# A change to a kernel

A Trainium2 kernel in raw Bass. Each change is traced through the code before it is run; then its result is given, and at the end why.

## The inputs

From the reference program:

~~~python
D_MODEL = 1024
BATCH = 1
SEQ = 512
DEPTH = 2
CHUNK = 64
Q_BLOCK = 128
DSA_Q_BLOCK = 64
ROPE_THETA = 10000.0
HEAD_DIM = 64
LN_EPS = 1e-5
DIFF_HEADS = 4
DIFF_V_DIM = 2 * HEAD_DIM
DSA_HEADS = 8
IDX_HEADS = 4
DSA_TOPK_MAX = 256
IDX_W_SCALE = (IDX_HEADS * HEAD_DIM) ** -0.5
FOX_HEADS = 8
N_BRANCH = 3
BRANCH_WIDTH = 512
N_EXPERTS = 32
N_GROUPS = 4
EXPERTS_PER_GROUP = N_EXPERTS // N_GROUPS
TOP_K = 2
D_EXPERT = 512
MOE_BLOCK = 128
DEEPNORM_ALPHA = (2 * DEPTH) ** 0.25
DEEPNORM_BETA = (8 * DEPTH) ** -0.25
DIFF_QK_WIDTH = DIFF_HEADS * 2 * HEAD_DIM
DIFF_V_WIDTH = DIFF_HEADS * DIFF_V_DIM
DSA_WIDTH = DSA_HEADS * HEAD_DIM
IDX_Q_WIDTH = IDX_HEADS * HEAD_DIM
FOX_WIDTH = FOX_HEADS * HEAD_DIM
IN_SPLITS = (DIFF_QK_WIDTH, DIFF_QK_WIDTH, DIFF_V_WIDTH,
             DSA_WIDTH, DSA_WIDTH, DSA_WIDTH,
             IDX_Q_WIDTH, HEAD_DIM, IDX_HEADS,
             FOX_WIDTH, FOX_WIDTH, FOX_WIDTH, FOX_HEADS,
             N_BRANCH * D_MODEL)
def setup_inputs(seed: int = 0) -> dict:
    key = jax.random.key(seed)
    ks = jax.random.split(key, 20)
    def nrm(k, shape, scale):
        return jax.random.normal(k, shape, jnp.float32) * scale
    x = nrm(ks[0], (BATCH, SEQ, D_MODEL), 1.0)
    offset = jax.random.randint(ks[1], (BATCH, 1), 0, SEQ, dtype=jnp.int32)
    positions = offset + jnp.arange(SEQ, dtype=jnp.int32)[None, :]
    return {
        'x': x,
        'positions': positions,
        'ln_in_g': 1.0 + nrm(ks[2], (D_MODEL,), 0.02),
        'ln_in_b': nrm(ks[3], (D_MODEL,), 0.02),
        'w_in': nrm(ks[4], (DEPTH, D_MODEL, IN_WIDTH), D_MODEL ** -0.5),
        'b_forget': 3.0 + nrm(ks[5], (DEPTH, FOX_HEADS), 0.5),
        'diff_lam': nrm(ks[6], (DEPTH, 4, HEAD_DIM), 0.1),
        'diff_norm_g': 1.0 + nrm(ks[7], (DEPTH, DIFF_V_DIM), 0.02),
        'w_br': nrm(ks[8], (DEPTH, N_BRANCH, BRANCH_WIDTH, D_MODEL),
                    BRANCH_WIDTH ** -0.5 * DEEPNORM_BETA),
        'w_o': nrm(ks[9], (DEPTH, D_MODEL, D_MODEL), D_MODEL ** -0.5 * DEEPNORM_BETA),
        'ln1_g': 1.0 + nrm(ks[10], (DEPTH, D_MODEL), 0.02),
        'ln1_b': nrm(ks[11], (DEPTH, D_MODEL), 0.02),
        'w_router': nrm(ks[12], (D_MODEL, N_EXPERTS), D_MODEL ** -0.5),
        'b_router': nrm(ks[13], (N_EXPERTS,), 0.01),
        'w_gate': nrm(ks[14], (DEPTH, N_EXPERTS, D_MODEL, D_EXPERT), D_MODEL ** -0.5),
        'w_up': nrm(ks[15], (DEPTH, N_EXPERTS, D_MODEL, D_EXPERT), D_MODEL ** -0.5),
        'w_down': nrm(ks[16], (DEPTH, N_EXPERTS, D_EXPERT, D_MODEL),
                      D_EXPERT ** -0.5 * DEEPNORM_BETA),
        'ln2_g': 1.0 + nrm(ks[17], (DEPTH, D_MODEL), 0.02),
        'ln2_b': nrm(ks[18], (DEPTH, D_MODEL), 0.02),
    }
def setup_inputs(seed=0):
    import zlib
    import numpy as np
    out = dict(_drawn_inputs(seed))
    spreads = {}
    factors = {'diff_norm_g': 3.552}
    for name, (base, spread) in spreads.items():
        noise = np.random.default_rng([zlib.crc32(name.encode()), seed]).standard_normal(out[name].shape)
        drawn = base * np.exp(spread * noise) if base else spread * noise
        out[name] = __import__('jax').numpy.asarray(drawn.astype(out[name].dtype))
    for name, factor in factors.items():
        out[name] = (out[name] * factor).astype(out[name].dtype)
    return out
~~~

## The kernel

This version passes the check below. Parts that the changes do not touch are left out, as marked.

~~~python
import math
from contextlib import ExitStack
import numpy as np
import concourse.bass as bass
from concourse import mybir
ALU = mybir.AluOpType
ACT = mybir.ActivationFunctionType
AX = mybir.AxisListType
F32 = mybir.dt.float32
BF16 = mybir.dt.bfloat16
I32 = mybir.dt.int32
F32R = mybir.dt.float32r
U32 = mybir.dt.uint32
P = 128
T = 512
NT = T // P
D = 1024
KD = D // P
# ... lines 19 to 27 left out
NEXP = 32
# ... lines 29 to 32 left out
BW = 512
KB = BW // P
# ... lines 35 to 38 left out
BRANCHES = ("f", "d", "s")
WBR = dict(d=0, s=1, f=2)
PAIRS = 4
NSTEP = PAIRS * NT
Q_ORDER = (0, 3, 1, 2)
CAP = 64
NOV = (2 * T - 1) // CAP
OVQ = (T - 1) // CAP
NBLK = NEXP + NOV
EPT = 8
NTURN = NEXP // EPT
RING = 4
MRING = 3
XRING = RING + 4
PIECE = 4096
# ... lines 54 to 60 left out
    def __init__(self, book, name, sem, turns=NTURN):
        self.book, self.sem, self.turns = book, sem, turns
# ... lines 63 to 66 left out
    def tick(self, key=None, by=1):
        s = self.book.scope
        self.n[s] += by
        if key is not None:
            self.marks[key] = (s, self.n[s])
        return by
# ... lines 73 to 86 left out
    def at(self, key, l=0, i=NTURN - 1):
        s, n = self.marks.get(key, ("pre", 0))
        return self.value(s, n, l, i)
# ... lines 90 to 104 left out
        self.read = read
def trunk(nc, book, ins, out):
# ... lines 107 to 109 left out
    C = CAP
    h_rows = nc.dram_tensor("h_rows", [T, D], F32).ap()
    y_halves = nc.dram_tensor("y_halves", [2 * T * 2, D // 2], F32).ap()
    with ExitStack() as ctx:
        def sb(name, shape, dt=F32):
            return ctx.enter_context(nc.sbuf_tensor(name, shape, dt))
        def signal(name, turns=NTURN):
            return Signal(book, name, ctx.enter_context(nc.semaphore(name)), turns)
        ps = ctx.enter_context(nc.psum_tensor("ps", [P, 8, 512], F32))
        bank = [Bank(book, b, ps[:, b, :], ctx.enter_context(nc.semaphore(f"bank{b}_full")),
                     ctx.enter_context(nc.semaphore(f"bank{b}_read"))) for b in range(8)]
        h = sb("h", [P, NT, D])
        with nc.sbuf_tensor("xslot", [P, 2, PIECE], F32) as xslot:
            pass
        hT_hi, hT_lo = sb("hT_hi", [P, KD, T], F32R), sb("hT_lo", [P, KD, T], F32R)
        with nc.sbuf_tensor("wslot", [P, PIECE], F32) as wslot:
            pass
        w_hi, w_lo = sb("w_hi", [P, 2, UNIT], F32R), sb("w_lo", [P, 2, UNIT], F32R)
# ... lines 128 to 134 left out
        c0 = P + C + NEXP
        half_less = cf[:, c0 + 3:c0 + 4]
        place = cf[:, c0 + 4:c0 + 4 + 2 * NT].rearrange("p (k t) -> p k t", k=2)
        inv_freq, sign_half, m_half = cf[:, c0:c0 + 1], cf[:, c0 + 1:c0 + 2], cf[:, c0 + 2:c0 + 3]
# ... lines 139 to 141 left out
        WRW = KD * NEXP + P - NEXP
        wr_hi, wr_lo = sb("wr_hi", [P, WRW], F32R), sb("wr_lo", [P, WRW], F32R)
        br = sb("br", [P, NEXP])
        b_f = sb("b_f", [P, 1])
        lamw = sb("lamw", [P, 8])
        laminit = sb("laminit", [P, 2])
        norm_g = sb("norm_g", [P, P])
        iw = sb("iw", [P, NT, IDX_H])
        small = sb("small", [P, 36])
# ... lines 151 to 156 stand in the diff
        v = scr[:, 4096:6144].rearrange("p (b t) -> p b t", t=T)
        yT = scr[:, 6144:10240].rearrange("p (b t) -> p b t", t=T)
        iqT = scr[:, 6144:7168].rearrange("p (b t) -> p b t", t=T)
        ikT = scr[:, 7168:7680]
        oT = scr[:, 10240:12288].rearrange("p (b t) -> p b t", t=T)
        pbuf = scr[:, 12288:14336].rearrange("p (n j k) -> p n j k", n=2, j=2)
        z = [scr[:, 12288:12800], scr[:, 12800:13312]]
# ... lines 164 to 170 stand in the diff
        ffx, ffe = scr[0:8, 15360:15872], scr[0:8, 15872:16384]
        lamv = scr[:, 7680:7936].rearrange("p (a d) -> p a d", d=HD)
        score3 = sb("score3", [P, T])
        score = {1: scr[:, 7936:8192], 2: scr[:, 9216:9600], 3: score3[:, :]}
        cT, c_rest = scr[0:8, 10240:10752], scr[0:8, 10752:11264]
        c_part = scr[0:8, 11264:11520].bitcast(BF16)
        c_parts = scr[0:CROWS, 9728:9984].bitcast(BF16)
# ... lines 178 to 183 stand in the diff
        got = [[scr[:, 6144 + (2 * t + k) * 1024:6144 + (2 * t + k + 1) * 1024] for k in range(2)] for t in range(NT)]
        xT = [scr[:, 10240 + n * KD * C:10240 + (n + 1) * KD * C].rearrange("p (k c) -> p k c", c=C) for n in range(2)]
        act_g = [scr[C:2 * C, 11264 + n * DE:11264 + (n + 1) * DE] for n in range(2)]
        hid = [scr[C:2 * C, 12288 + n * DE:12288 + (n + 1) * DE] for n in range(2)]
        hidT = [scr[:, 13312 + n * FE * C:13312 + (n + 1) * FE * C].rearrange("p (k c) -> p k c", c=C) for n in range(2)]
        RT = 14336
# ... lines 190 to 233 left out
        idle = ctx.enter_context(nc.semaphore("idle"))
# ... lines 235 to 258 left out
        lam_prod = signal("lam_prod")
        lam_exp = signal("lam_exp")
        cum_ready = signal("cum_ready")
        keep_ready = signal("keep_ready")
        max_ready = signal("max_ready")
        p_ready = signal("p_ready")
        ssq_ready = signal("ssq_ready")
# ... lines 266 to 271 stand in the diff
        rows_written = signal("rows_written")
        xin_land = [signal(f"xin_land{n}") for n in range(2)]
        y_stored = [signal(f"y_stored{n}") for n in range(2)]
        ysb_free = [signal(f"ysb_free{n}") for n in range(2)]
        got_land = [signal(f"got_land{t}") for t in range(NT)]
        got_used = signal("got_used")
# ... lines 278 to 293 left out
        pieces = ["idx"]
        for b in BRANCHES:
            pieces += [b + "q", b + "k", b + "v", b + "g0", b + "g1", b + "br"]
        pieces += ["wo0", "wo1"]
        in_slot = {name: n % MRING for n, name in enumerate(pieces)}
        slots = [ring[:, s, :] for s in range(RING)]
        slots += [xslot[:, 0, :], xslot[:, 1, :], scr[:, 0:PIECE], wslot[:, :]]
        def cols(slot, k0=KD):
# ... lines 302 to 311 stand in the diff
                return w[:, 2 * q:2 * q + 2, :]
            return w[:, :, q * P:(q + 1) * P]
        def unit_part(part, name, q):
            k, c = raw_unit(name, q).shape[1:]
            return part[:, unit_no[name, q] % 2, 0:k * c].rearrange("p (k c) -> p k c", c=c)
        def unit_end(name, q):
            if name == "idx":
# ... lines 319 to 324 stand in the diff
        def wait_unit_used(eng, name, q, l):
            key = unit_end(name, q)
            if key is None:
                eng.wait_ge(unit_used.sem, unit_used.at((name, q), l))
            else:
# ... lines 330 to 337 stand in the diff
            return (5, 7)[n % 2] if br == "d" else 7
        def pt_bank(br, j):
            return 4 if br == "d" else 4 + j
        def width(t):
            return (t + 1) * P
        def tile_of(n):
            return Q_ORDER[n % NT]
        def tok(t):
            return slice(t * P, (t + 1) * P)
        with nc.Block() as block:
# ... lines 348 to 375 left out
            def _(sp):
# ... lines 377 to 389 left out
                with sp.Fori(0, DEPTH) as l:
                    book.scope = "layer"
                    one = bass.ds(l, 1)
                    def multiplied(key, i=NTURN - 1):
                        b = book.where.get(key, 0)
                        sp.wait_ge(bank[b].full.sem, bank[b].full.at(key, l, i))
                        alone(sp)
                    def released(name):
                        if name in last_reader:
                            multiplied(last_reader[name])
# ... lines 400 to 402 left out
                    for n, name in enumerate(pieces):
                        s = in_slot[name]
# ... lines 405 to 414 left out
                        if n >= MRING:
                            released(pieces[n - MRING])
# ... lines 417 to 423 left out
                        elif name[1:] == "br":
                            parts = [(w_br[one, WBR[name[0]]].rearrange("o (k p) c -> p (o k) c", p=P), cols(s, KB))]
                        elif name[:2] == "wo":
                            r0 = int(name[2]) * BW
                            parts = [(w_o[one, r0:r0 + BW, :].rearrange("o (k p) c -> p (o k) c", p=P), cols(s, KB))]
                        else:
                            c = COL[name] if name in COL else COL["g"] + WBR[name[0]] * D + int(name[2]) * BW
                            parts = [(w_in[one, :, c:c + BW].rearrange("o (k p) c -> p (o k) c", p=P), cols(s))]
# ... lines 432 to 434 left out
                        s, m = expert_slot(n // 3, n % 3), n % 3
                        src = (w_gate, w_up, w_down)[m][one, e].rearrange("o q p c -> p (o q c)")
                        sp.dma_start(slots[s], src).then_inc(land[s].sem, land[s].tick(key, 16))
                    def used(n, i=NTURN - 1):
                        multiplied(("y", n // 3) if n % 3 == 2 else ("gu", n // 3), i)
                    for n in range(XRING):
                        if n == 0:
                            multiplied(("o", "s", NSTEP - 1))
                        elif n == 1:
                            multiplied(("g", "s", KD - 1))
                        elif expert_slot(n // 3, n % 3) < MRING:
                            released([p_ for p_ in pieces if in_slot[p_] == expert_slot(n // 3, n % 3)][-1])
                        elif expert_slot(n // 3, n % 3) == MRING:
                            sp.wait_ge(y_ready.sem, y_ready.at("y", l))
                            alone(sp)
                        else:
                            multiplied("router")
                        expert_piece(n, ("first", n), slice(n // 3, n // 3 + 1))
                    with sp.Fori(0, NTURN - 1) as i:
# ... lines 454 to 459 left out
                    for n in range(3 * EPT - XRING):
# ... lines 461 to 463 left out
                        expert_piece(after, None, slice(e, e + 1))
                    multiplied(("y", EPT - 1))
# ... lines 466 to 469 left out
            def _(pe):
                mm = nc.tensor.matmul
                turn = {"pj": 0}
                def free(b, l=0, i=0):
                    pe.wait_ge(bank[b].read, bank[b].full.now(l, i))
                def filled(ins, b, key):
                    book.where[key] = b
                    ins.then_inc(bank[b].full.sem, bank[b].full.tick(key))
                def in_sbuf(b, key, l=0, i=NTURN - 1):
                    pe.wait_ge(bank[b].read, bank[b].full.at(key, l, i))
                def transpose_tile(key, t, l=0):
                    pe.wait_ge(h_ready.sem, h_ready.at((key, t), l))
                    for half in range(2):
                        b = 2 * (t % 2) + half
                        free(b, l)
# ... lines 485 to 492 left out
                def split_product(out, a, b, first, last):
                    mm(out, a[0], b[1], start=first, stop=False)
                    mm(out, a[1], b[0], start=False, stop=False)
                    return mm(out, a[0], b[0], start=False, stop=last)
                def unit(name, q, l):
                    pe.wait_ge(lo_ready.sem, lo_ready.at((name, q), l))
                    parts = [unit_part(part, name, q) for part in (w_hi, w_lo)]
                    return lambda k, c=slice(None): [part[:, k, c] for part in parts]
                def hT(k, c=slice(None)):
                    return hT_hi[:, k, c], hT_lo[:, k, c]
                def project(key, l, name, q, b=None):
# ... lines 504 to 506 left out
                    w = unit(name, q, l)
                    free(b, l)
                    for k in range(KD):
                        ins = split_product(bank[b].t, w(k), hT(k), k == 0, k == KD - 1)
# ... lines 511 to 514 left out
                def landed(name, l):
                    s = in_slot[name]
                    pe.wait_ge(land[s].sem, land[s].at(name, l))
                def index_logits(l):
                    projected(["iq0", "iq1", "ik"], l, "idx")
                    w = unit("idx", 3, l)
                    b = turn["pj"] % 4
                    turn["pj"] += 1
                    free(b, l)
                    for k in range(KD):
                        ins = split_product(bank[b].t[0:IDX_W - 352, :], w(k), hT(k), k == 0, k == KD - 1)
                    filled(ins, b, "iwff")
                    pe.wait_ge(roped.sem, roped.at("ik", l))
                    for t in range(1, NT):
                        if t == 2:
                            pe.wait_ge(iwT_ready.sem, iwT_ready.at("iwT", l))
                            alone(pe)
                            free(6, l)
# ... lines 533 to 537 left out
                        for hd in range(IDX_H):
                            free(hd, l)
                            rows = slice(HD * (hd % 2), HD * (hd % 2) + HD)
                            ins = mm(bank[hd].t[:, 0:width(t)], iqT[rows, hd // 2, tok(t)],
# ... lines 542 to 544 left out
                def queries_keys_values(br, l):
                    for what in "qk":
                        name = br + what
                        projected([(name, n) for n in range(KB)], l, name)
                    name = br + "v"
                    first = turn["pj"]
                    turn["pj"] += NT
                    for q in range(4):
                        w = unit(name, q, l)
                        for t in range(NT):
                            b = (first + t) % 4
                            if q == 0:
                                free(b, l)
                            for k in range(2):
                                ins = split_product(bank[b].t, hT(2 * q + k, tok(t)), w(k), q + k == 0, q + k == 4)
# ... lines 560 to 563 left out
                def attention(br, l):
                    if br == "f":
                        pe.wait_ge(cum_ready.sem, cum_ready.at("cum", l))
                    else:
                        pe.wait_ge(roped.sem, roped.at((br + "k", KB - 1), l))
                    if br == "s":
                        pe.wait_ge(keep_ready.sem, keep_ready.at("keep", l))
                    for t in range(NT):
                        in_sbuf(book.where[(br + "v", t)], (br + "v", t), l)
                    def scores(n):
# ... lines 574 to 576 left out
                        for j in range(2):
                            free(2 * (n % 2) + j, l)
                        for j in range(2):
                            rows = slice(HD * j, HD * j + HD)
                            mm(bank[2 * (n % 2) + j].t[:, 0:W], qT[rows, p, tok(t)], kT[rows, p, 0:W], start=True,
                               stop=part and br != "f")
                        for j in range(2):
                            b = 2 * (n % 2) + j
                            o = bank[b].t
                            if br == "f":
                                mm(o[:, 0:W], pick[:, 2 * p + j:2 * p + j + 1].to_broadcast([CROWS, P]), c_parts[:, 0:W], start=False, stop=True)
                            if not part:
                                ins = mm(o[:, 0:W], identb, keep[:, (t - 1) * T:(t - 1) * T + W], start=False,
                                         stop=True)
                            else:
                                ins = mm(o[:, t * P:W], identb, causal_mask if br == "f" else chunk_mask,
                                         start=False, stop=True, skip_group_check=True)
                            filled(ins, b, ("score", br, n, j))
                    def turn_probs(n):
                        t = tile_of(n)
                        pe.wait_ge(p_ready.sem, p_ready.at((br, n), l))
                        for j in range(1 if br == "d" else 2):
                            b = pt_bank(br, j)
                            free(b, l)
# ... lines 601 to 604 left out
                    def gate_half(n):
                        c, part = divmod(n, 2)
                        w = unit(br + "g" + str(c // 4), c % 4, l)
                        if part == 0:
                            free(6, l)
                        for k in range(part * KD // 2, (part + 1) * KD // 2):
                            ins = split_product(bank[6].t, w(k), hT(k), k == 0, k == KD - 1)
                        if part:
                            filled(ins, 6, ("g", br, c))
                    def values(n):
                        p, t = n // NT, tile_of(n)
                        b = o_bank(br, n)
                        free(b, l)
                        if br == "d":
                            in_sbuf(pt_bank(br, 0), ("pt", br, n, 0), l)
                            for k in range(t + 1):
                                ins = mm(bank[b].t[:, 0:P], ptb[:, n % 2, k * P:(k + 1) * P], v[:, k, tok(p)],
                                         start=(k == 0), stop=(k == t))
                        else:
                            for j in range(2):
                                in_sbuf(4 + j, ("pt", br, n, j), l)
                            for k in range(t + 1):
                                for j in range(2):
                                    ins = mm(bank[b].t[j * HD:(j + 1) * HD, 0:P],
# ... lines 629 to 632 left out
                    def turn_normed(n):
                        b = o_bank(br, n)
                        free(b, l)
                        filled(nc.tensor.transpose(bank[b].t[:, 0:P], onorm[n % 2], ident), b, ("on", n))
                    for n in range(NSTEP + 4):
                        if n < NSTEP:
                            scores(n)
                        if 2 <= n < NSTEP + 2:
                            turn_probs(n - 2)
                        if n < NSTEP:
                            gate_half(n)
                        if 3 <= n < NSTEP + 3:
                            values(n - 3)
# ... lines 646 to 662 stand in the diff
                    landed("wo1", l)
                    for t in range(NT):
                        for half in range(2):
                            b = 4 + (2 * t + half) % 4
                            free(b, l)
                            for k in range(KD):
                                w = cols(in_slot["wo0" if k < KB else "wo1"], KB)
                                ins = mm(bank[b].t, yT[:, k, tok(t)], w[:, k % KB, half * 512:(half + 1) * 512],
                                         start=(k == 0), stop=(k == KD - 1))
# ... lines 672 to 675 left out
                def transposed(key, l):
                    for t in (NT - 2, NT - 1):
                        for half in range(2):
                            in_sbuf(2 * (t % 2) + half, (key, t, half), l)
                def route(l):
                    transposed("ln1", l)
                    free(4, l)
                    for k in range(KD):
                        ins = split_product(bank[4].t, [part[:, k * NEXP:k * NEXP + P] for part in (wr_hi, wr_lo)], hT(k),
                                            k == 0, k == KD - 1)
                    filled(ins, 4, "router")
                    in_sbuf(4, "router", l)
                    alone(pe)
                    free(6, l)
# ... lines 690 to 695 left out
                    free(5, l)
                    for t in range(NT + 1):
                        for u in range(min(t + 1, NT)):
                            ins = mm(bank[5].t[:, t * NEXP:(t + 1) * NEXP], tri if u == t else ones, both[:, u, :],
# ... lines 700 to 702 left out
                    free(5, l)
                    for k in range(2):
                        for t in range(NT):
                            for half in range(2):
                                ins = mm(bank[5].t[half * C:(half + 1) * C, 0:NBLK], row_hot[:, k, t, :],
                                         blk_val[:, k, t, :], start=(k + t == 0), stop=(k == 1 and t == NT - 1))
                    filled(ins, 5, "places")
                def turn_rows(n, b):
                    for k in range(KD):
# ... lines 712 to 714 left out
                def gate_up(n, slots, b):
                    wg, wu = cols(slots[0]), cols(slots[1])
                    for k in range(KD):
                        mm(bank[b].t[0:C, :], xT[n][:, k, :], wg[:, k, :], start=(k == 0), stop=(k == KD - 1))
                        ins = mm(bank[b].t[C:2 * C, :], xT[n][:, k, :], wu[:, k, :], start=(k == 0),
                                 stop=(k == KD - 1))
# ... lines 721 to 726 left out
                def down(n, s, b):
                    w = cols(s, FE)
                    for f in range(FE):
                        for half in range(2):
                            ins = mm(bank[b].t[half * C:(half + 1) * C, :], hidT[n][:, f, :],
                                     w[:, f, half * 512:(half + 1) * 512], start=(f == 0), stop=(f == FE - 1))
                    return ins
                def expert_rows(e, landed_at, l, i=0):
                    n = e % 2
                    pe.wait_ge(xin_land[n].sem, landed_at)
                    free(n, l, i)
                    alone(pe)
                    filled(turn_rows(n, n), n, ("x", e))
                def expert_turn(l, i):
                    def piece_landed(e, m):
                        s, n = expert_slot(e, m), 3 * e + m
                        pe.wait_ge(land[s].sem, land[s].at(("first", n % XRING), l) + i * land[s].total["pair"]
                                   + 16 * (n // XRING))
                        return s
                    for e in range(EPT):
                        n = e % 2
                        free(n, l, i)
                        slots = [piece_landed(e, m) for m in range(2)]
                        free(2 + 2 * n, l, i)
                        filled(gate_up(n, slots, 2 + 2 * n), 2 + 2 * n, ("gu", e))
                        expert_rows(e + 1, xin_land[(e + 1) % 2].start(l, i) + 16 * ((e + 1) // 2), l, i)
                        in_sbuf(2 + 2 * n, ("gu", e), l, i)
                        free(3 + 2 * n, l, i)
# ... lines 755 to 757 left out
                        free(6 + n, l, i)
                        in_sbuf(3 + 2 * n, ("ht", e), l, i)
# ... lines 760 to 782 left out
                with pe.Fori(0, DEPTH) as l:
# ... lines 784 to 787 left out
                    for br_ in BRANCHES:
                        queries_keys_values(br_, l)
                        attention(br_, l)
                        gated_output(br_, l)
# ... lines 792 to 804 left out
            def _(act):
                rope_n = [0]
                split = [0]
                def filled(b, key, l=0, i=NTURN - 1):
                    act.wait_ge(bank[b].full.sem, bank[b].full.at(key, l, i))
                def in_sbuf(b, key, l=0, i=NTURN - 1):
                    act.wait_ge(bank[b].read, bank[b].full.at(key, l, i))
                def copy(dst, b, src, scale=1.0):
                    nc.scalar.activation(dst, src, ACT.Copy, scale=scale).then_inc(bank[b].read, 1)
                def take_hT(key, l=0):
                    for t in range(NT):
                        for half in range(2):
                            b = 2 * (t % 2) + half
                            filled(b, (key, t, half), l)
                            nc.scalar.activation(hT_hi[:, 4 * half:4 * half + 4, tok(t)], bank[b].t.rearrange(
                                "p (k c) -> p k c", c=P), ACT.Copy).then_inc(hT_hi_ready.sem,
                                                                            hT_hi_ready.tick((key, t, half)))
                def split_to(last, l):
                    while split[0] <= unit_no[last]:
                        name, q = units[split[0]]
                        s = in_slot[name]
                        act.wait_ge(land[s].sem, land[s].at(name, l))
                        if split[0] >= 2:
                            wait_unit_used(act, *units[split[0] - 2], l)
                        nc.scalar.activation(unit_part(w_hi, name, q), raw_unit(name, q), ACT.Copy).then_inc(
                            hi_ready.sem, hi_ready.tick((name, q)))
                        split[0] += 1
                def take_z(key, l, scale=1.0, after=None):
# ... lines 833 to 839 left out
                    in_sbuf(b, key, l)
# ... lines 841 to 844 left out
                def take_projections(br, l):
                    if br != "f":
                        for c in (KD - 2, KD - 1):
                            before = BRANCHES[BRANCHES.index(br) - 1]
                            in_sbuf(c % 4, ("br", before, c), l)
                    for what in "qk":
                        for n in range(KB):
                            key = (br + what, n)
                            split_to(units[unit_no[key] + 1], l)
                            sc = SCALE if what == "q" else 1.0
                            if br == "f":
                                b = book.where.get(key, 0)
                                filled(b, key, l)
                                copy((qT if what == "q" else kT)[:, n, :], b, bank[b].t, sc)
                            else:
                                take_z(key, l, sc)
                    split_to((br + "v", 3), l)
# ... lines 862 to 865 left out
                    split_to((br + "g0", 1), l)
                def attention(br, l):
                    first = unit_no[br + "g0", 0]
                    for n in range(NSTEP + 4):
                        if n < NSTEP:
# ... lines 871 to 880 left out
                        if 2 <= n < NSTEP + 2:
# ... lines 882 to 884 left out
                            if m >= 2:
                                filled(o_bank(br, m - 2), ("o", br, m - 2), l)
                            copy(ptb[:, m % 2, 0:width(tile_of(m))], b, bank[b].t[:, 0:width(tile_of(m))])
                        if n < NSTEP and n % 2:
                            filled(6, ("g", br, n // 2), l)
                            copy(gate[:, n // 2, :], 6, bank[6].t)
                        if 3 <= n < NSTEP + 3:
                            m = n - 3
                            b = o_bank(br, m)
# ... lines 894 to 896 left out
                                                     accum_out=ssq[m % 2]).then_inc(ssq_ready.sem, ssq_ready.tick(m))
                            else:
                                copy(oT[:, m // NT, tok(tile_of(m))], b, bank[b].t[:, 0:P])
                        if br == "d" and n >= 4:
                            m = n - 4
                            b = o_bank(br, m)
# ... lines 903 to 918 stand in the diff
                nc.scalar.activation(cos, z[1], ACT.Sin).then_inc(act_seq.sem, act_seq.tick("trig"))
                take_hT("ln0")
                act.wait_ge(const_land.sem, const_land.at("all"))
                nc.scalar.activation(wr_hi[:, 0:KD * NEXP], wr, ACT.Copy).then_inc(wr_hi_ready.sem, wr_hi_ready.tick("wr"))
                count_blocks(act)
                with act.Fori(0, DEPTH) as l:
# ... lines 925 to 929 left out
                    for n, key in enumerate(("iq0", "iq1", "ik")):
                        split_to(("idx", n + 1), l)
                        take_z(key, l)
                    split_to(("fq", 1), l)
# ... lines 934 to 948 left out
                    for br_ in BRANCHES:
                        take_projections(br_, l)
                        attention(br_, l)
                        gates(br_, l)
# ... lines 953 to 957 left out
                    nc.scalar.activation(h[:, :, :], h[:, :, :], ACT.Copy, scale=ALPHA).then_inc(
# ... lines 959 to 986 left out
            def _(dve):
# ... lines 988 to 992 left out
                def filled(b, key, l=0, i=NTURN - 1):
                    dve.wait_ge(bank[b].full.sem, bank[b].full.at(key, l, i))
                def in_sbuf(b, key, l=0, i=NTURN - 1):
                    dve.wait_ge(bank[b].read, bank[b].full.at(key, l, i))
                def split_to(last, l):
                    while split[0] <= unit_no[last]:
                        name, q = units[split[0]]
                        dve.wait_ge(hi_ready.sem, hi_ready.at((name, q), l))
                        V.tensor_tensor(unit_part(w_lo, name, q), raw_unit(name, q),
                                        unit_part(w_hi, name, q).bitcast(F32), ALU.subtract).then_inc(
                            lo_ready.sem, lo_ready.tick((name, q)))
                        split[0] += 1
                def take_hT(key, t, l):
                    for half in range(2):
                        b = 2 * (t % 2) + half
                        dst = slice(4 * half, 4 * half + 4), tok(t)
                        dve.wait_ge(hT_hi_ready.sem, hT_hi_ready.at((key, t, half), l))
                        V.tensor_tensor(hT_lo[:, dst[0], dst[1]], bank[b].t.rearrange("p (k c) -> p k c", c=P),
                                        hT_hi[:, dst[0], dst[1]].bitcast(F32), ALU.subtract).then_inc(bank[b].read, 1)
                def layer_norm(key, l, source):
# ... lines 1013 to 1021 left out
                    def normalise(t):
# ... lines 1023 to 1025 left out
                        link(V.scalar_tensor_tensor(h[:, t, :], h[:, t, :], moments[:, t, 0:1], ln_g,
                                                    ALU.subtract, ALU.mult), l)
# ... lines 1028 to 1037 left out
                def rope(r, key, src_key, dst, l):
                    zb = book.where.get(src_key, 0)
                    in_sbuf(zb, src_key, l)
# ... lines 1041 to 1046 left out
                def index_scores(l):
                    m = 0
                    for t in range(1, NT):
                        W = width(t)
                        for hd in range(IDX_H):
                            in_sbuf(hd, ("logit", t, hd), l)
# ... lines 1053 to 1061 left out
                def forget_sums(l):
                    in_sbuf(book.where.get("iwff", 0), "iwff", l)
# ... lines 1064 to 1066 left out
                    link(V.scalar_tensor_tensor(ffx, ffx, 0.0, ffe, ALU.min, ALU.subtract), l)
                    link(V.memset(c_parts, 0.0), l)
                    link(V.tensor_tensor_scan(cT, zeros[0:8, 0:1].to_broadcast([8, T]), ffx, 0.0, ALU.add, ALU.add), l)
                    rest = cT
                    for part in range(3):
                        link(V.tensor_copy(c_part, rest), l)
                        if part < 2:
                            link(V.tensor_tensor(c_rest, rest, c_part, ALU.subtract), l)
# ... lines 1075 to 1078 left out
                def pick_keys(l, n, last):
                    for m in range(n, last):
                        t, r = 1 + m // (TOPK // 8), m % (TOPK // 8)
                        alone(dve)
                        link(V.max(top8, score[t]), l)
                        alone(dve)
                        link(V.match_replace(score[t], top8, score[t], TAKEN), l)
                        if r == TOPK // 8 - 1:
                            V.tensor_scalar(keep[:, (t - 1) * T:(t - 1) * T + width(t)], score[t], 0.5 * TAKEN, NEG,
                                            ALU.is_gt, ALU.mult).then_inc(keep_ready.sem, keep_ready.tick("keep"))
                def lambdas(l):
                    dve.wait_ge(lam_exp.sem, lam_exp.at("lam", l))
                    link(V.tensor_tensor(lamw[:, 6:7], lamw[:, 5:6], lamw[:, 4:5], ALU.subtract), l)
                    V.tensor_tensor(neg_lam, lamw[:, 6:7], laminit[:, 0:1], ALU.subtract).then_inc(
                        dve_seq.sem, dve_seq.tick())
                    link(V.tensor_scalar(norm_g[:, :], norm_g[:, :], laminit[:, 1:2], None, ALU.mult), l)
                def attention(br, l):
                    first = unit_no[br + "g0", 0]
# ... lines 1097 to 1103 left out
                    def normalise(n):
# ... lines 1105 to 1108 left out
                        in_sbuf(b, ("score", br, n, 0), l)
                        in_sbuf(b + 1, ("score", br, n, 1), l)
# ... lines 1111 to 1120 left out
                    def take_probs(n):
                        W = width(tile_of(n))
                        filled(5, ("pt", br, n, 1), l)
                        if n >= 2:
                            filled(o_bank(br, n - 2), ("o", br, n - 2), l)
                        V.tensor_copy(ptb[:, n % 2, 512:512 + W], bank[5].t[:, 0:W]).then_inc(bank[5].read, 1)
                    def head_norm(n):
                        b = o_bank(br, n)
# ... lines 1129 to 1132 left out
                    for n in range(NSTEP + 3):
                        if n < NSTEP:
                            row_max(n)
                        if 1 <= n < NSTEP + 1:
                            normalise(n - 1)
                        if br != "d" and 2 <= n < NSTEP + 2:
                            take_probs(n - 2)
# ... lines 1140 to 1152 stand in the diff
                        V.tensor_tensor(dst, gate[:, c, :], bank[b].t, ALU.mult).then_inc(bank[b].read, 1)
                        in_sbuf(b, ("br", br, c), l)
                        if br != BRANCHES[0]:
# ... lines 1156 to 1163 stand in the diff
                            b = 4 + (2 * t + half) % 4
                            filled(b, ("m", t, half), l)
                            hh = h[:, t, half * 512:(half + 1) * 512]
                            V.scalar_tensor_tensor(hh, hh, ALPHA, bank[b].t, ALU.mult, ALU.add).then_inc(
                                bank[b].read, 1)
                            in_sbuf(b, ("m", t, half), l)
                    return source
                def route(l):
# ... lines 1172 to 1177 left out
                    in_sbuf(6, "aff", l)
# ... lines 1179 to 1223 left out
                    in_sbuf(5, "rank", l)
                    L(V.tensor_scalar(ovc, ovc, MAGIC, None, ALU.add))
                    N(V.tensor_scalar(ovc, ovc, MAGIC, 0.0, ALU.subtract, ALU.max))
# ... lines 1227 to 1229 left out
                    N(V.tensor_scalar(quo, quo, MAGIC, None, ALU.subtract))
                    L(V.tensor_tensor_scan(cum, zeros[:, 0:NEXP], ovc, 0.0, ALU.add, ALU.add))
                    L(V.tensor_tensor(base, cum, ovc, ALU.subtract))
# ... lines 1233 to 1236 left out
                    L(V.tensor_tensor(r8a, r8a, eidf, ALU.subtract))
# ... lines 1238 to 1261 left out
                def indices(l):
# ... lines 1263 to 1265 left out
                    link(V.tensor_scalar(second, at, 2.0 * T + 0.5, -float(T), ALU.is_gt, ALU.mult), l)
# ... lines 1267 to 1270 left out
                    in_sbuf(5, "places", l)
# ... lines 1272 to 1291 left out
                link(V.tensor_scalar(r2, r2, MAGIC, None, ALU.subtract))
# ... lines 1293 to 1304 left out
                V.tensor_tensor(wr_lo[:, 0:KD * NEXP], wr, wr_hi[:, 0:KD * NEXP].bitcast(F32), ALU.subtract).then_inc(
                    wr_ready.sem, wr_ready.tick("wr"))
                for part in (wr_hi, wr_lo):
                    V.memset(part[:, KD * NEXP:WRW].bitcast(F32), 0.0).then_inc(wr_ready.sem, wr_ready.tick("wr"))
# ... lines 1309 to 1312 left out
                with dve.Fori(0, DEPTH) as l:
                    book.scope = "layer"
                    split[0] = 0
                    for r, (key, dst) in enumerate((("iq0", iqT[:, 0, :]), ("iq1", iqT[:, 1, :]), ("ik", ikT))):
                        split_to(units[r + 2], l)
                        rope(r, key, key, dst, l)
                    split_to(("fq", 1), l)
# ... lines 1320 to 1329 left out
                    in_sbuf(6, "iw", l)
                    index_scores(l)
                    dve.wait_ge(small_land.sem, small_land.at("all", l))
                    pairs = lamv[:, :, :].rearrange("p (a b) d -> p a b d", b=2)
                    link(V.tensor_tensor(pairs[:, :, 0, :], pairs[:, :, 0, :], pairs[:, :, 1, :], ALU.mult), l)
                    V.tensor_reduce(lamw[:, 2:4], pairs[:, :, 0, :], AX.X, ALU.add).then_inc(
                        lam_prod.sem, lam_prod.tick("lam"))
# ... lines 1337 to 1343 stand in the diff
                        if br_ != "f":
                            for what, dst in (("q", qT), ("k", kT)):
                                for n in range(KB):
# ... lines 1347 to 1352 stand in the diff
                    layer_norm("ln1", l, mixer_rows(l))
                    route(l)
                    indices(l)
                    schedule(l)
                    def rows(e, i=0):
                        n = e % 2
# ... lines 1359 to 1396 left out
            def _(pool):
# ... lines 1398 to 1420 left out
                def gather_rows(n, sig, key=None, idx=None):
                    pool.indirect_dma_start(
                        out=xin[n], out_offset=None, in_=h_rows,
                        in_offset=bass.IndirectOffsetOnAxis(ap=x_now[n] if idx is None else idx, axis=0),
                        bounds_check=T - 1, oob_is_err=False).then_inc(sig.sem, sig.tick(key, 16))
                def scatter_rows(n, sig, key=None):
                    pool.indirect_dma_start(
                        out=y_halves, out_offset=bass.IndirectOffsetOnAxis(ap=y_now[n], axis=0),
                        in_=ysb[n], in_offset=None,
                        bounds_check=4 * T - 1, oob_is_err=False).then_inc(sig.sem, sig.tick(key, 16))
# ... lines 1431 to 1440 left out
                with pool.Fori(0, DEPTH) as l:
                    book.scope = "layer"
                    for n in range(NSTEP):
# ... lines 1444 to 1451 left out
                    for n in (NSTEP - 2, NSTEP - 1):
                        b = o_bank("s", n)
# ... lines 1454 to 1548 left out
def kernel(**inputs):
# ... lines 1550 to 1555 left out
    while True:
# ... lines 1557 to 1559 left out
        out = nc.dram_tensor("out", (1, T, D), F32, kind="ExternalOutput").ap()
# ... lines 1561 to 1565 left out
~~~

## The check

Each version is built for the chip and then run in the instruction-level simulator with its race detector on. The run must end, and the outputs must be finite and agree with the reference within bounds. A version can fail by a data race, a semaphore race, a deadlock, NaN or inf, wrong values, a read of memory that it has not written, or a refusal by the build. The simulator fills memory that was never written with NaN and refuses most reads of bytes that still belong to an earlier tile. The race detector takes semaphore waits and drains, with what follows from them, as order. Queue order serves between TensorE's matmuls and transposes, except in the row-tile case below; on another engine it does not order a compute instruction's write after an earlier compute instruction's read, whatever the distance. It also counts as data races, when nothing orders them, two engines on one PSUM bank and 32-partition quadrant, reads included; two matmuls from different row tiles of one tiling mode into one bank and quadrant; and two Pool instructions in which different Q7 cores both read or both write the same 16 partitions, the cores being counted from each operand's start partition. A wait on an engine's compute instruction covers its earlier compute instructions. Most reads of SBUF or PSUM bytes last written under another tensor's name are refused, padding included.

## Change 1, to the kernel above

~~~diff
--- before.py
+++ after.py
@@ -151,6 +151,10 @@
         stats = sb("stats", [P, NT, 2, 6])
         moments = sb("moments", [P, NT, 2])
         rstd = sb("rstd", [P, NT])
+        with ExitStack() as under:
+            under.enter_context(nc.sbuf_tensor("under_o", [P, 12288], F32))
+            o_hi = under.enter_context(nc.sbuf_tensor("o_hi", [P, KB, T], F32R))
+            o_lo = under.enter_context(nc.sbuf_tensor("o_lo", [P, KB, T], F32R))
         scr = sb("scr", [P, 18176])
         qT = scr[:, 0:2048].rearrange("p (b t) -> p b t", t=T)
         kT = scr[:, 2048:4096].rearrange("p (b t) -> p b t", t=T)
@@ -164,7 +168,6 @@
         r1, r2 = scr[:, 13312:13824], scr[:, 13824:14336]
         z_turned = [scr[:, 14336:14848], scr[:, 14848:15360]]
         gate = ring[:, MRING, :].rearrange("p (c t) -> p c t", t=T)
-        prod = scr[:, 13312:13824]
         ptb = scr[:, 14336:16384].rearrange("p (n w) -> p n w", n=2)
         wr = scr[:, 14336:14336 + KD * NEXP]
         relu = [scr[:, 14336:14848], scr[:, 14848:15360]]
@@ -178,6 +181,7 @@
         keep = scr[:, 16384:17152].bitcast(BF16)
         cos, sin = scr[:, 17152:17664], scr[:, 17664:18176]
         onorm = [score3[:, 0:P], score3[:, P:2 * P]]
+        prod = score3[:, :]
         ln_g, ln_b = scr[:, 4096:5120], scr[:, 5120:6144]
         xin = [scr[0:C, 7424:8448], scr[0:C, 8448:9472]]
         ysb = [scr[:, 9472:9984], scr[:, 16640:17152]]
@@ -266,6 +270,8 @@
         rms_ready = signal("rms_ready")
         y_ready = signal("y_ready")
         gate_ready = signal("gate_ready")
+        o_hi_ready = signal("o_hi_ready")
+        o_lo_ready = signal("o_lo_ready")
         aff_ready = signal("aff_ready")
         hot_ready = signal("hot_ready")
         index_ready = signal("index_ready")
@@ -302,10 +308,12 @@
             return slots[slot].rearrange("p (k c) -> p k c", k=k0)
         IDX_W, IWT, FFT = 424, 32, 64
         idx_cols = ring[:, in_slot["idx"], 0:KD * IDX_W].rearrange("p (k c) -> p k c", c=IDX_W)
-        units = [(name, q) for name in pieces if name[1:] != "br" and name[:2] != "wo" for q in range(4)]
+        units = [(name, q) for name in pieces if name[:2] != "wo" for q in range(4)]
         unit_no = {unit: n for n, unit in enumerate(units)}
         def raw_unit(name, q):
             w = cols(in_slot[name])
+            if name[1:] == "br":
+                return cols(in_slot[name], KB)[:, :, q * 2 * P:(q + 1) * 2 * P]
             if name == "idx":
                 return idx_cols[:, :, q * P:(q + 1) * P] if q < 3 else idx_cols[:, :, 352:IDX_W]
             if name[1:] == "v":
@@ -319,6 +327,8 @@
                 return ("iq0", "iq1", "ik", "iwff")[q]
             if name[1:] == "v" and q < 3:
                 return None
+            if name[1:] == "br":
+                return ("br", name[0], 2 * q + 1)
             if name[1] == "g":
                 return ("g", name[0], 4 * int(name[2]) + q)
             return (name, q)
@@ -330,8 +340,6 @@
                 b = book.where.get(key, 0)
                 eng.wait_ge(bank[b].full.sem, bank[b].full.at(key, l))
         last_reader = {"wo0": ("m", NT - 1, 1), "wo1": ("m", NT - 1, 1)}
-        for b in BRANCHES:
-            last_reader[b + "br"] = ("br", b, KD - 1)
         def expert_slot(e, m):
             return (6, 7, 0, MRING, 1, 2, 4, 5)[(3 * e + m) % XRING]
         def o_bank(br, n):
@@ -646,17 +654,18 @@
                         if br == "d" and n >= 4:
                             turn_normed(n - 4)
                 def gated_output(br, l):
-                    for n in ((NSTEP - 2, NSTEP - 1) if br == "d" else (NSTEP - 1,)):
-                        b = o_bank(br, n)
-                        in_sbuf(b, ("on", n) if br == "d" else ("o", br, n), l)
-                    landed(br + "br", l)
-                    wb = cols(in_slot[br + "br"], KB)
-                    for c in range(KD):
-                        free(c % 4, l)
+                    for c0 in range(0, KD, 2):
+                        w = unit(br + "br", c0 // 2, l)
+                        for c in (c0, c0 + 1):
+                            free(c % 4, l)
                         for k in range(KB):
-                            ins = mm(bank[c % 4].t, wb[:, k, c * P:(c + 1) * P], oT[:, k, :], start=(k == 0),
-                                     stop=(k == KB - 1))
-                        filled(ins, c % 4, ("br", br, c))
+                            if c0 == 0:
+                                pe.wait_ge(o_lo_ready.sem, o_lo_ready.at((br, k), l))
+                            for c in (c0, c0 + 1):
+                                ins = split_product(bank[c % 4].t, w(k, slice((c - c0) * P, (c - c0 + 1) * P)),
+                                                    (o_hi[:, k, :], o_lo[:, k, :]), k == 0, k == KB - 1)
+                                if k == KB - 1:
+                                    filled(ins, c % 4, ("br", br, c))
                 def output(l):
                     pe.wait_ge(y_ready.sem, y_ready.at("y", l))
                     landed("wo0", l)
@@ -903,16 +912,22 @@
                             filled(b, ("on", m), l)
                             copy(oT[:, m // NT, tok(tile_of(m))], b, bank[b].t[:, 0:P])
                         if n < NSTEP and n % 2:
-                            split_to(units[first + min(n // 2 + 2, KD - 1)], l)
+                            split_to(units[first + n // 2 + 2], l)
                 def gates(br, l):
                     first = unit_no[br + "g0", 0]
+                    for k in range(KB):
+                        in_sbuf(o_bank(br, NT * k + NT - 1), ("on", NT * k + NT - 1) if br == "d" else
+                                ("o", br, NT * k + NT - 1), l)
+                        nc.scalar.activation(o_hi[:, k, :], oT[:, k, :], ACT.Copy).then_inc(
+                            o_hi_ready.sem, o_hi_ready.tick((br, k)))
+                    split_to(units[first + KD + 1], l)
                     in_sbuf(6, ("g", br, KD - 1), l)
                     alone(act)
                     for c in range(KD):
                         nc.scalar.activation(gate[:, c, :], gate[:, c, :], ACT.Sigmoid).then_inc(
                             gate_ready.sem, gate_ready.tick((br, c)))
-                        if c in (1, 3):
-                            split_to(units[min(first + KD + c // 2, len(units) - 1)], l)
+                        if c in (2, 4, 6, 7):
+                            split_to(units[min(first + KD + {2: 2, 4: 3, 6: 4, 7: 5}[c], len(units) - 1)], l)
                 book.scope = "pre"
                 act.wait_ge(angle_ready.sem, angle_ready.at("angles"))
                 nc.scalar.activation(sin, z[0], ACT.Sin).then_inc(act_seq.sem, act_seq.tick())
@@ -1140,13 +1155,18 @@
                         if br == "d" and n >= 3:
                             head_norm(n - 3)
                         if 2 <= n < NSTEP and n % 2 == 0:
-                            split_to(units[first + min(n // 2 + 1, KD - 1)], l)
+                            split_to(units[first + n // 2 + 1], l)
                 def gated_sum(br, l):
+                    for k in range(KB):
+                        dve.wait_ge(o_hi_ready.sem, o_hi_ready.at((br, k), l))
+                        V.tensor_tensor(o_lo[:, k, :], oT[:, k, :], o_hi[:, k, :].bitcast(F32), ALU.subtract).then_inc(
+                            o_lo_ready.sem, o_lo_ready.tick((br, k)))
+                    split_to(units[unit_no[br + "br", 1]], l)
                     first = unit_no[br + "g0", 0]
                     for c in range(KD):
                         b = c % 4
                         if br == "f":
-                            pick_keys(l, 32 + 2 * c, 34 + 2 * c)
+                            pick_keys(l, 24 + 2 * min(c, 4), 24 + 2 * min(c + 1, 4))
                         dve.wait_ge(gate_ready.sem, gate_ready.at((br, c), l))
                         filled(b, ("br", br, c), l)
                         dst = yT[:, c, :] if br == BRANCHES[0] else prod
@@ -1156,8 +1176,8 @@
                             V.tensor_tensor(yT[:, c, :], yT[:, c, :], prod, ALU.add).then_inc(
                                 y_ready.sem, y_ready.tick("y"))
                             dve.wait_ge(y_ready.sem, y_ready.now(l))
-                        if c in (2, 4):
-                            split_to(units[min(first + KD + c // 2 - 1, len(units) - 1)], l)
+                        if c in (1, 3, 5, 7):
+                            split_to(units[min(first + KD + 2 + c // 2, len(units) - 1)], l)
                 def mixer_rows(l):
                     def source(t):
                         for half in range(2):
@@ -1337,7 +1357,7 @@
                     forget_sums(l)
                     lambdas(l)
                     for m in range(12):
-                        pick_keys(l, 8 * m // 3, 8 * (m + 1) // 3)
+                        pick_keys(l, 2 * m, 2 * m + 2)
                         split_to(units[unit_no["fq", 2] + m], l)
                     r = 3
                     for br_ in BRANCHES:
@@ -1347,6 +1367,9 @@
                                     split_to(units[unit_no[br_ + what, n] + 2], l)
                                     rope(r, (br_ + what, n), (br_ + what, n), dst[:, n, :], l)
                                     r += 1
+                                    if br_ == "d":
+                                        m = 32 + 2 * (KB * (what == "k") + n)
+                                        pick_keys(l, m, m + 2)
                             split_to((br_ + "g0", 1), l)
                         attention(br_, l)
                         gated_sum(br_, l)
~~~

### Trace

**Step 1. Hunks in order.**
1. `under_o` (12288 columns), `o_hi` and `o_lo` (4×512 F32R each) are opened and closed just before `scr`, so they lie under it: `o_hi` on scr 12288:14336, `o_lo` on 14336:16384.
2. and 3. `prod` moves from scr 13312:13824 to `score3`, which also holds `onorm` and `score[3]`.
4. Signals `o_hi_ready` and `o_lo_ready` are new.
5. `units` now takes in the `br` pieces, four units each, and `raw_unit` gives [P, 4, 256] for them.
6. `unit_end` maps a br unit to `("br", branch, 2q+1)`.
7. The `last_reader` entries for `fbr`, `dbr`, `sbr` go.
8. `gated_output` uses split products from `w_hi`/`w_lo` and `o_hi`/`o_lo` instead of raw weights and `oT`.
9. ACT: the cap on `split_to` in attention goes, `gates` writes `o_hi`, and later splits move.
10. to 12. DVE: the same cap goes, `gated_sum` writes `o_lo`, and `pick_keys` and `split_to` calls move.
13. and 14. `pick_keys` starts with 2 per trip; the d projections take over rounds 32 to 47.

**Step 2. Rounds of `pick_keys`.** Are 48 rounds still run, once each? The first loop gives m = 0..23. In `gated_sum("f")`, c = 0 gives 24,25, c = 3 gives 30,31, and c = 4..7 give `range(32, 32)`, which is empty. In d, q with n = 0 gives 32,33 and k with n = 3 gives 46,47. The old code also ran 0..31 and then 32..47. With three tiles that is 16 rounds each.

`score[2]` at scr 9216:9600 now lives until m = 31. The f result `yT[:, 6, :]` covers 9216:9728 and is written at c = 6, three trips later. `yT[:, 3, :]` covers 7680:8192, over `score[1]`, which ended at m = 15. `keep_ready.at("keep")` takes the last mark, and PE waits on it only for s. No loss here.

**Step 3. `prod` on `score3`.** Does it hit live scores or `onorm`? In f, `dst` is `yT`, so `prod` is unused. In d its first write follows `filled(b, ("br", br, c), l)`; those matmuls come after the `turn_normed` transposes on PE, so PE's reads of `onorm` are covered. `score[3]` ends at m = 47, before d's attention. Each next write of `prod` follows `dve.wait_ge(y_ready.sem, y_ready.now(l))`. The place is sound.

**Step 4. `o_hi`/`o_lo` over `pbuf` and `ptb`.** Could ACT write `o_hi` while PE still turns probabilities? `gates` follows the whole attention loop and its k = 3 wait covers pair 15, but k = 0 is written first. For d, `filled(b, ("on", m), l)` with m = 15 is printed before; for f and s the wait before `copy(oT...)` is in left-out lines. That copy must read the bank, and `in_sbuf(o_bank(br, 3), ...)` alone would cover only pair 3, so this closes only as far as the copy's unseen wait. DVE writes `o_lo` after `o_hi_ready`, so it inherits ACT's order.

At the other end, d's and s's `take_z` overwrite `o_hi`. Before it ACT does `in_sbuf(c % 4, ("br", before, c), l)` for c = 6, 7, and c = 7 is the last matmul group filled. PE has then finished with both tensors. Both are written in full before they are read, under their own names.

**Step 5. Shapes and operands.** A br unit is 4×256 = 1024 columns, like a v unit of 2×512. For c0 = 2, `w(k, slice(128, 256))` is weight column 256+128 = 384 = 3·128, which fits c = 3. The operands are F32R on both sides, 128 by 128 and 128 by 512, into one bank. ACT may write `o_hi` and DVE may read it as F32, both in SBUF.

**Step 6. The two unit slots and a possible cycle.** Let g0 unit 0 be `first`; the br units are first+8 to first+11. ACT at n = 1 splits to first+2; at n = 13 to first+8, which needs unit first+6, finished by `gate_half(13)`, already awaited through `filled(6, ("g", br, 6))`; at n = 15 to first+9, which needs gate 7, also already awaited. In `gates`, c = 2 splits first+10, which needs `("br", br, 1)`. PE makes that from units first+8 and first+9 and from `o_lo`. DVE makes `o_lo` from `o_hi`, written at the start of `gates`, and first+9's low part by its own `split_to`. DVE's multiply at c = 0, 1 needs gates 0 and 1, done before ACT's c = 2. So the circle does not close. DVE at c = 1 splits first+10, whose high part ACT issues at c = 2 without waiting on gate 3. For s the `len(units) - 1` bound is first+11, so nothing runs past the list.

**Step 7. Who else uses the bytes of `w_hi`/`w_lo`?** `wslot` is opened and closed just before them, so it lies on the same bytes, and `slots[7]` is `wslot[:, :]`. The tuple `(6, 7, 0, MRING, 1, 2, 4, 5)` sends expert piece n = 1, that is `w_up` of the first expert, into slot 7. SP issues that load after

`elif n == 1: multiplied(("g", "s", KD - 1))`

That was the last product from `w_hi`/`w_lo` in a layer while br weights stayed raw. Now four more units of `sbr` follow: units first+8 to first+11, written by ACT and DVE and read by PE until `("br", "s", 7)`. Does something earlier on SP's queue cover this? The piece loop ends with wo0 at n = 19 and wo1 at n = 20, whose `released(pieces[n - MRING])` names sg0 and sg1. Piece n = 0 waits for `("o", "s", 15)`. The first wait that concerns `sbr` is at n = 2: `expert_slot(0, 2)` is 0, whose last piece is index 18, `sbr`. It comes after the n = 1 DMA was issued.

So with `("g", "s", 7)` full, SP starts a 16 KiB per partition write over `w_hi` and `w_lo`. At that moment `sbr` units 0 and 1 are being split or waiting to be multiplied, and units 2 and 3 are not yet written, because ACT holds them back until `("br", "s", 1)` and `("br", "s", 3)`. No semaphore orders the DMA against ACT's and DVE's writes or PE's reads. The hunks do not touch this wait.

**Step 8. What the conflict looks like.** The DMA page of the Trainium skill says the ordering an author has is a semaphore wait, and none stands here. Besides the unordered pair, PE could read `w_hi` bytes last written as `wslot`, or expert 0's up weights could be spoiled. Those depend on when the bytes land; the lack of order does not.

**Step 9. Removed `last_reader` entries.** `released("sbr")` now takes the path in left-out lines that already serves other unit pieces. What it waits for cannot be seen, and the finding does not need it.

**Step 10. Weighing.** Key rounds, `prod`, shapes and the slot order hold up. The expert load into `wslot` behind `("g", "s", KD - 1)` is unordered with the new use of `w_hi`/`w_lo` by `sbr` on every schedule, in the first layer already. A refused read of bytes under another name is possible but rests on landing time. The forecast is a data race.

Verdict before the run: it fails with a data race (chance of passing: 4 in 100).

### Result

The version read memory that it had not written, or went out of bounds.

~~~text
RuntimeError: Attempt to read data for sbuf tensor w_hi (id: 11) accessed memory that's potentially conflicting with
  - wslot (line 125, 
~~~

## Trying a fix

Steps 7 and 8 found it: `w_hi` (id 11) is read over bytes last written as `wslot`, the tensor of line 125; the message is cut after that. SP's wait for expert piece 1 has to name the last `sbr` product, ("br", "s", KD - 1).

~~~diff
--- before.py
+++ after.py
@@ -450,5 +450,5 @@
                             multiplied(("o", "s", NSTEP - 1))
                         elif n == 1:
-                            multiplied(("g", "s", KD - 1))
+                            multiplied(("br", "s", KD - 1))
                         elif expert_slot(n // 3, n % 3) < MRING:
                             released([p_ for p_ in pieces if in_slot[p_] == expert_slot(n // 3, n % 3)][-1])
~~~

The last `sbr` product follows every split and every PE read of both weight parts, so the load into slot 7 is ordered behind them. It needs no later SP load, so no cycle arises. Slot 6 and slots 4 and 5 keep waits that cover their readers. What remains is a fault that the early stop hid: the left-out Pool lines, or the left-out tail of `released`, may touch the bytes of `o_hi` and `o_lo`. Chance of passing: 82 in 100.

The patched version passed the check.

The run bears out that the load of expert piece 1 needed only a later wait; it passed without a report, though not on a chip. The patch cures the fault: SP now issues that load after the last `sbr` product. It gives up the overlap of this load with those products, which was itself the fault. The printed code shows no other place to mend. The change's other hunks passed together, and none was tested alone.

## Why change 1 failed

The deciding rule is the check's: most reads of SBUF or PSUM bytes last written under another tensor's name are refused. In the kernel before the change, gate 7 was the last use of `w_hi` and `w_lo` in a layer, because the `br` weights were multiplied straight from the ring; that protected the old wait.

A chip could be harmed: nothing orders the DMA before or after the later reads. The Trainium skill's DMA page puts any semaphore wait of a DMA on the issuing sequencer, and SP's waits before this load do not name the `sbr` products.

The trace in hindsight. Step 7 reached the cause; steps 8 and 10 chose the wrong symptom. Step 8 says the refused read depends "on when the bytes land; the lack of order does not", and step 10 ranks the race first on that ground. It was assumed, unchecked, that the race report comes before the refusal.

The printed code shows that the refused read was to be expected for a load landing in time: after `("o", "s", NSTEP - 1)` PE still has to await ACT's first `o_hi` copy and DVE's first `o_lo` subtraction before its first `sbr` product, and the other three of each before its first pair of groups ends, and it reads four units in all. The check's last sentence names exactly this refusal.

Step 7 is loose on timing. It ties the start of the load to `("g", "s", 7)`, although it has just said that piece n = 0 waits for `("o", "s", 15)`, and that later wait sets the moment. PE fills that in trip n = 18 and gate 7 in trip n = 15. By then ACT has written the high parts of `sbr` units 0 and 1 and DVE the low part of unit 0, and PE's waits for the turned probabilities of pair 15 put those writes before the load. Step 7's "No semaphore orders the DMA against ACT's and DVE's writes" is therefore too wide: it holds for the later writes and for the reads.

Step 6 names one unit too many. `gated_output` makes `("br", br, 1)` from unit first+8 alone, as `unit_end` has it; first+9 serves `("br", br, 2)` and `("br", br, 3)`. Its conclusion that no cycle closes does not need the extra unit. Step 1 numbers 14 hunks where the diff has 13: the DVE hunks it calls 10 to 12 are 10 and 11, and its 13 and 14 are 12 and 13.

The patched version's run showed no second fault.

To carry over. When a change gives a buffer a later last use, find every tensor opened on the same bytes and check that what is waited for before its next write puts that write after the new last use, by name or by what follows from it. If the aliased bytes carry another name and reads follow the load, weigh the refused read beside the race.
